# A change to a kernel

A Trainium2 kernel in Tile for eight cores. Each change is traced through the code before it is run; then its result is given, and at the end why.

## The inputs

From the reference program:

~~~python
D_MODEL = 1024
BATCH = 1
SEQ = 256
DEPTH = 1
DEC_BATCH = 1
DEC_SEQ = 4096
PAST_LEN = 512
GRID_W = 64
CHUNK = 128
ROWS_PER_CHUNK = CHUNK // GRID_W
D_MIX = D_MODEL
D_A = D_MIX // 2
D_B = D_MIX - D_A
HEAD_A = 64
H_A = D_A // HEAD_A
H_B = 8
HEAD_B = D_B // H_B
LORA_W = 64
LORA_A = 64
D_IN = 3 * D_A + D_A + 2 * LORA_W + 2 * LORA_A + 3 * D_B
NORM_EPS = 1e-6
GN_EPS = 6.4e-4
DECAY_OFFSET = 0.5
L2_EPS = 1e-12
kernel_name = 'bidir_rwkv7_chunk_gmlp_hybrid_step'
_drawn_inputs = setup_float32
def setup_float32(seed: int = 0) -> dict:
    key = jax.random.key(0)
    ks = jax.random.split(key, 32)
    f32 = jnp.float32
    nrm = lambda k, shape, s: s * jax.random.normal(k, shape, f32)
    st_shape = (DEC_BATCH, DEPTH, H_A, HEAD_A, HEAD_A)
    return {
        'x_prompt': nrm(ks[0], (BATCH, SEQ, D_MODEL), 1.0),
        'x_sample': nrm(ks[1], (DEC_BATCH, DEC_SEQ, D_MODEL), 1.0),
        'c': nrm(ks[2], (DEC_BATCH, D_MODEL), 1.0),
        'state_fwd': nrm(ks[3], st_shape, 1.0),
        'state_bwd': nrm(ks[4], st_shape, 1.0),
        'c_ctx': nrm(ks[5], (D_MODEL,), 1.0),
        'ln_pre': 1.0 + nrm(ks[6], (DEPTH, D_MODEL), 0.05),
        'ln_post': 1.0 + nrm(ks[7], (DEPTH, D_MODEL), 0.05),
        'w_mod': nrm(ks[8], (DEPTH, D_MODEL, 3 * D_MODEL), 0.5 * D_MODEL ** -0.5),
        'b_mod': nrm(ks[9], (DEPTH, 3 * D_MODEL), 0.02),
        'w_in': nrm(ks[10], (DEPTH, D_MODEL, D_IN), D_MODEL ** -0.5),
        'ts_mu': 0.25 + nrm(ks[11], (DEPTH, 2, 3 * D_A), 0.1),
        'w0': nrm(ks[12], (DEPTH, 2, D_A), 0.5),
        'w_up': nrm(ks[13], (DEPTH, 2, LORA_W, D_A), 0.5 * LORA_W ** -0.5),
        'a0': nrm(ks[14], (DEPTH, 2, D_A), 0.2),
        'a_up': nrm(ks[15], (DEPTH, 2, LORA_A, D_A), 0.5 * LORA_A ** -0.5),
        'k_k': 0.85 + nrm(ks[16], (DEPTH, 2, D_A), 0.05),
        'k_a': 1.0 + nrm(ks[17], (DEPTH, 2, D_A), 0.05),
        'r_k': nrm(ks[18], (DEPTH, 2, H_A, HEAD_A), 0.1),
        'gn_w': 1.0 + nrm(ks[19], (DEPTH, D_A), 0.05),
        'gn_b': nrm(ks[20], (DEPTH, D_A), 0.02),
        'sgu_ln_g': 1.0 + nrm(ks[21], (DEPTH, D_B), 0.05),
        'sgu_ln_b': nrm(ks[22], (DEPTH, D_B), 0.02),
        'w_s': nrm(ks[23], (DEPTH, H_B, CHUNK, CHUNK), CHUNK ** -0.5),
        'b_s': 1.0 + nrm(ks[24], (DEPTH, H_B, CHUNK), 0.1),
        'w_out': nrm(ks[25], (DEPTH, D_MIX, D_MODEL), D_MIX ** -0.5),
    }
def setup_float32(seed=0):
    import zlib
    import numpy as np
    out = dict(_drawn_inputs(seed))
    spreads = {}
    factors = {'state_fwd': 8.0,
     'state_bwd': 8.0,
     'ln_post': 3.847,
     'gn_w': 7.265,
     'gn_b': 40.31,
     'sgu_ln_g': 6.514,
     'sgu_ln_b': 36.21,
     'b_s': 3.208,
     'r_k': 3.412}
    for name, (base, spread) in spreads.items():
        noise = np.random.default_rng([zlib.crc32(name.encode()), seed]).standard_normal(out[name].shape)
        drawn = base * np.exp(spread * noise) if base else spread * noise
        out[name] = __import__('jax').numpy.asarray(drawn.astype(out[name].dtype))
    for name, factor in factors.items():
        out[name] = (out[name] * factor).astype(out[name].dtype)
    return out
def setup_inputs():
    return {k: jnp.asarray(v).astype(jnp.bfloat16) for k, v in setup_float32(0).items()}
~~~

## The kernel

This version passes the check below. Parts that the changes do not touch are left out, as marked.

~~~python
import math
import numpy as np
import ml_dtypes
import concourse.bass as bass
import concourse.tile as tile
from concourse import mybir
from concourse.kernels.custom_comms.mesh import tile_mesh_allgather_device
BF = mybir.dt.bfloat16
F32 = mybir.dt.float32
ACT = mybir.ActivationFunctionType
ALU = mybir.AluOpType
EG = [list(range(8))]
L = 546
PO = 514
NC = 9
CK = 64
CDEC = math.exp(-0.5)
def input_shard_spec():
    m = ("core_a", "core_b", "hbm")
    return {"w_mod": (None, None, m), "b_mod": (None, m)}
def _consts():
    P = np.arange(128)
    t = P % 64
    cols = {}
    arrs = []
    off = 0
    def add(name, a):
        nonlocal off
        a = np.asarray(a, np.float32).reshape(128, -1)
        cols[name] = (off, a.shape[1])
        arrs.append(a)
        off += a.shape[1]
    add("ident", np.eye(128))
    c = np.arange(64)
    add("i64", (t[:, None] == c[None, :]))
    lt = (c[None, :] < t[:, None]).astype(np.float32)
    gt = (c[None, :] > t[:, None]).astype(np.float32)
    ge = (c[None, :] >= t[:, None]).astype(np.float32)
    le = (c[None, :] <= t[:, None]).astype(np.float32)
    top = (P < 64)[:, None]
    def vari(a, b):
        return [a, b, np.where(top, a, b)]
    def dbl(a):
        return np.concatenate([a, a], 1)
    add("mN", np.concatenate([dbl(x) for x in vari(-lt, -gt)], 1))
    add("mNT", np.concatenate([dbl(x) for x in vari(-gt, -lt)], 1))
    add("mQ", np.concatenate([dbl(x) for x in vari(ge, le)], 1))
    add("mK", np.concatenate([dbl(x) for x in (-lt, -lt, -gt, -gt, -lt, -gt)], 1))
    blk64 = (P[:, None] // 64 == P[None, :] // 64)
    add("tri", np.concatenate([blk64 & (P[:, None] <= P[None, :]), blk64 & (P[:, None] >= P[None, :])], 1))
    cnt = np.zeros((128, 2, 544))
    tt = np.arange(544)
    cnt[0, 0] = tt % 64 + 1
    cnt[0, 1] = np.where(tt < 512, 64 - tt % 64, 32 - tt % 32)
    add("cnt", cnt)
    add("ones", np.ones((128, 128)))
    blk = (P[:, None] // 64 == P[None, :] // 64).astype(np.float32)
    add("blk", blk)
    add("cen", np.eye(128) - blk / 64)
    sk = np.zeros((128, 8, 16))
    for d in range(2):
        for j in range(4):
            for e in range(2):
                sk[64 * e:64 * e + 64, d * 4 + j, d * 8 + 2 * j + e] = 1
    add("selk", sk)
    sg = np.zeros((128, 4, 8))
    for m in range(4):
        for f in range(2):
            sg[64 * f:64 * f + 64, m, 2 * m + f] = 1 / 64
    add("selg", sg)
    skT = np.zeros((128, 1024))
    for r in range(16):
        skT[r, 64 * r:64 * r + 64] = 1
    add("selkT", skT)
    sgT = np.zeros((128, 512))
    for r in range(8):
        sgT[r, 64 * r:64 * r + 64] = 1
    add("selgT", sgT)
    return np.concatenate(arrs, 1).astype(ml_dtypes.bfloat16), cols
def _flags():
    f = np.ones((8, 4), np.float32)
    f[0, 0] = 0
    f[7, 1] = 0
    f[0, 2] = 0
    f[7, 3] = 0
    return f.astype(ml_dtypes.bfloat16)
def kernel(tc, ins, outs):
    nc = tc.nc
    PE, V, S, G = nc.tensor, nc.vector, nc.scalar, nc.gpsimd
    load = {"a": 0.0, "v": 0.0}
    def ncols(ap):
        n = 1
        for s in ap.shape[1:]:
            n *= s
        return n
    def evac(out, in_, eng=None):
        n = ncols(in_)
        ca, cv = 190 + 0.83 * n, 70 + 1.04 * n
        if eng is None:
            eng = "a" if load["a"] + ca <= load["v"] + cv else "v"
        if eng == "a":
            load["a"] += ca
            return S.copy(out, in_)
        load["v"] += cv
        return V.tensor_copy(out, in_)
    def act(out, in_, func, **kw):
        load["a"] += 200 + 0.83 * ncols(in_)
        return S.activation(out, in_, func, **kw)
    def tt(out, a, b, op=ALU.mult, eng=None, psum=False):
        if eng is G:
            return G.tensor_tensor(out, a, b, op=op)
        load["v"] += 70 + (1.04 if psum else 0.55) * ncols(out)
        return V.tensor_tensor(out, a, b, op=op)
    def mm(out, lhsT, rhs, start=True, stop=True):
        return PE.matmul(out, lhsT, rhs, start=start, stop=stop, skip_group_check=True)
    NOS = mybir.DependencyInfo(mybir.DependencyClass.NoSync, mybir.DependencyReason.DATA)
    def sep(prev):
        w = PE.ldweights(ident[:])
        for p in prev:
            tc.add_manual_dep(w.ins, p.ins.name, NOS, reason="row tiles share a bank")
        return w
    def after(insts, w):
        for p in insts:
            tc.add_manual_dep(p.ins, w.ins.name, NOS, reason="row tiles share a bank")
    xs, xp = ins["x_sample"], ins["x_prompt"]
    w_in, w_out = ins["w_in"], ins["w_out"]
    out_p, out_s, out_f, out_b = outs
    pid = nc.partition_id()
    carr, ccol = _consts()
    ctab = nc.inline_tensor(carr, name="ctab")
    ftab = nc.inline_tensor(_flags(), name="ftab")
    from contextlib import ExitStack
    top = ExitStack()
    pers = top.enter_context(tc.sbuf_pool(name="pers", bufs=1))
    ps = top.enter_context(tc.psum_pool(name="ps", bufs=1))
    def mmt(name="mm"):
        return ps.tile([128, 1024], F32, tag="mm", bufs=4, name=name)
    cst = pers.tile([128, carr.shape[1]], BF, name="cst")
    nc.sync.dma_start(cst[:], ctab[:, :])
    def C(name):
        o, n = ccol[name]
        return cst[:, o:o + n]
    class _I:
        def __getitem__(self, k):
            return C("ident")[k] if k != slice(None) else C("ident")
    ident = _I()
    idn = C("ident")
    i64 = C("i64")
    flg = pers.tile([128, 4], BF, name="flg")
    nc.sync.dma_start(flg[:], ftab[bass.ds(pid, 1), :].to_broadcast([128, 4]))
    epsn = pers.tile([128, 4], F32, name="epsn")
    V.memset(epsn[:, 0:1], 1e-6)
    V.memset(epsn[:, 1:2], 6.4e-4)
    V.memset(epsn[:, 2:3], 1e-12)
    V.memset(epsn[:, 3:4], 4e-6)
    p1 = ExitStack()
    wp = p1.enter_context(tc.sbuf_pool(name="wp", bufs=1))
    hT = wp.tile([128, 8, 548], BF, name="hT")
    eps_ = ExitStack()
    ep = eps_.enter_context(tc.sbuf_pool(name="ep", bufs=1))
    prow = ep.tile([128, 128], BF, name="prow")
    V.memset(prow[:], 0.0)
    R = {}
    nrow = 0
    def ld(name, ap, n):
        nonlocal nrow
        R[name] = nrow
        nc.scalar.dma_start(prow[nrow:nrow + n, :], ap)
        nrow += n
    ld("c", ins["c"].rearrange("o (r p) -> (o r) p", p=128), 8)
    ld("cc", ins["c_ctx"].rearrange("(r p) -> r p", p=128), 8)
    ld("bmod", ins["b_mod"].rearrange("o (r p) -> (o r) p", p=128), 3)
    ld("lnpre", ins["ln_pre"].rearrange("o (r p) -> (o r) p", p=128), 8)
    ld("lnpost", ins["ln_post"].rearrange("o (r p) -> (o r) p", p=128), 8)
    ld("a0", ins["a0"].rearrange("o d (r p) -> (o d r) p", p=128), 8)
    ld("kk", ins["k_k"].rearrange("o d (r p) -> (o d r) p", p=128), 8)
    ld("ka", ins["k_a"].rearrange("o d (r p) -> (o d r) p", p=128), 8)
    ld("rk", ins["r_k"].rearrange("o d (r e) p -> (o d r) (e p)", e=2), 8)
    ld("lng", ins["sgu_ln_g"].rearrange("o (r p) -> (o r) p", p=128), 4)
    for d in range(2):
        ld("mu%d" % d, ins["ts_mu"][:, d, 0:1024].rearrange("o (r p) -> (o r) p", p=128), 8)
    for d in range(2):
        ld("muv%d" % d, ins["ts_mu"][:, d, 1024:1536].rearrange("o (r p) -> (o r) p", p=128), 4)
    ld("gnb", ins["gn_b"].rearrange("o (r p) -> (o r) p", p=128), 4)
    pps = mmt("pps")
    ppsb = pps[:].bitcast(BF)
    PE.transpose(ppsb[:, 0:128], prow[:], idn)
    prm = pers.tile([128, 128], F32, name="prm")
    V.tensor_copy(prm[:], ppsb[:, 0:128])
    def pr(name, i, n=1):
        return prm[:, R[name] + i:R[name] + i + n]
    wm = ep.tile([128, 8, 384], BF, name="wm")
    nc.sync.dma_start(wm[:], ins["w_mod"][0].rearrange("(k p) n -> p k n", p=128))
    thc = ep.tile([128, 16], F32, name="thc")
    S.activation(thc[:], pr("c", 0, 16), ACT.Tanh, scale=0.5)
    sc = ep.tile([128, 8, 2], BF, name="sc")
    V.scalar_tensor_tensor(sc[:].rearrange("p k w -> p w k"), thc[:].rearrange("p (w k) -> p w k", w=2), 1.0,
                           pr("c", 0, 16).rearrange("p (w k) -> p w k", w=2), op0=ALU.add, op1=ALU.mult)
    mps = mmt("mps")
    for j in range(3):
        for k in range(8):
            mm(mps[:, 2 * j:2 * j + 2], wm[:, k, 128 * j:128 * j + 128], sc[:, k, :], start=(k == 0), stop=(k == 7))
    mmine = pers.tile([128, 6], F32, name="mmine")
    for j in range(3):
        V.tensor_scalar(mmine[:, 2 * j:2 * j + 2], mps[:, 2 * j:2 * j + 2], 0.5, pr("bmod", j), op0=ALU.mult, op1=ALU.add)
    mall = pers.tile([128, 8, 6], F32, name="mall")
    tile_mesh_allgather_device(tc, mall[:], mmine[:], "R p f -> S p R f", replica_groups=EG)
    mv = mall[:].rearrange("p r (j w) -> p w (r j)", j=3)
    shift = pers.tile([128, 2, 8], F32, name="shift")
    V.tensor_copy(shift[:], mv[:, :, 0:8])
    asc = pers.tile([128, 2, 8], F32, name="asc")
    V.scalar_tensor_tensor(asc[:], mv[:, :, 8:16], 1.0, pr("lnpre", 0, 8).unsqueeze(1).to_broadcast([128, 2, 8]),
                           op0=ALU.add, op1=ALU.mult)
    gp = pers.tile([128, 2, 8], F32, name="gp")
    tt(gp[:], mv[:, :, 16:24], pr("lnpost", 0, 8).unsqueeze(1).to_broadcast([128, 2, 8]))
    xt = [ep.tile([128, 1024], BF, name="xt%d" % i) for i in range(5)]
    for i in range(4):
        nc.sync.dma_start(xt[i][:], xs[0, bass.ds(pid * 512 + 128 * i, 128), :])
    V.memset(xt[4][:], 0.0)
    nc.sync.dma_start(xt[4][0:32, :], xp[0, bass.ds(pid * 32, 32), :])
    nc.sync.dma_start(xt[4][32:33, :], xp[0, bass.ds((pid * 32 + 255) % 256, 1), :])
    nc.sync.dma_start(xt[4][33:34, :], xp[0, bass.ds((pid * 32 + 32) % 256, 1), :])
    nc.sync.dma_start(xt[4][34:35, :], xs[0, bass.ds((pid * 512 + 4095) % 4096, 1), :])
    nc.sync.dma_start(xt[4][35:36, :], xs[0, bass.ds((pid * 512 + 512) % 4096, 1), :])
    ssq = ep.tile([128, 8], F32, name="ssq")
    xn = []
    for i in range(5):
        junk = ep.tile([128, 1024], BF, tag="junk", bufs=2, name="junk")
        S.activation(junk[:], xt[i][:], ACT.Square, accum_out=ssq[:, i:i + 1])
    rsx = ep.tile([128, 8], F32, name="rsx")
    S.activation(rsx[:, 0:5], ssq[:, 0:5], ACT.Sqrt, scale=1.0 / 1024, bias=epsn[:, 0:1])
    V.reciprocal(rsx[:, 0:5], rsx[:, 0:5])
    for i in range(5):
        t = ep.tile([128, 1024], BF, tag="xn%d" % i, name="xn")
        V.tensor_scalar(t[:], xt[i][:], rsx[:, i:i + 1], None, op0=ALU.mult)
        xn.append(t)
    for k in range(8):
        tp = mmt("tp")
# ... lines 239 to 251 left out
    def wload(name, c0, n):
        t = wp.tile([128, 8, 512], BF, tag="win", bufs=3, name="win")
        nc.sync.dma_start(t[:, :, 0:n], w_in[0, :, c0:c0 + n].rearrange("(k p) n -> p k n", p=128))
        wpieces[name] = t
    def proj(wfn):
        pt = mmt("pj")
        for k in range(8):
            mm(pt[:, 0:512], wfn(k), hT[:, k, 0:512], start=(k == 0), stop=(k == 7))
            mm(pt[:, 512:548], wfn(k), hT[:, k, 512:548], start=(k == 0), stop=(k == 7))
        return pt
    def c1(name, j):
        return lambda k: wpieces[name][:, k, 128 * j:128 * j + 128]
    mu = [[None] * 12 for _ in range(3)]
    muc = wp.tile([128, 3, 12], F32, name="muc")
# ... lines 266 to 270 left out
    def mkdg(base):
        dg = wp.tile([128, 12, 128], BF, tag="dg", bufs=2, name="dg")
        for i in range(12):
            a, b = i % 3, base + i // 3
            G.tensor_scalar(dg[:, i, :], idn, muc[:, a, b:b + 1], 0.0, op0=ALU.mult, op1=ALU.add)
        return dg
    act_p = ExitStack()
    rkvp = act_p.enter_context(tc.sbuf_pool(name="rkvp", bufs=1))
    rT = rkvp.tile([128, 4, L], BF, name="rT")
    kT = rkvp.tile([128, 4, L], BF, name="kT")
    vT = pers.tile([128, 4, L], BF, name="vT")
    def shifted(dst, dg, j, wfn):
        pt = proj(wfn)
        pre = wp.tile([128, 548], BF, tag="pre", bufs=2, name="pre")
        evac(pre[:], pt[:, 0:548])
        st = mmt("st")
        for a, o in ((2, 1), (0, 0), (1, 2)):
            mm(st[:, 0:512], dg[:, 3 * j + a, :], pre[:, o:o + 512], start=(a == 2), stop=(a == 1))
            mm(st[:, 512:546], dg[:, 3 * j + a, :], pre[:, o + 512:o + 546], start=(a == 2), stop=(a == 1))
        evac(dst[:, j, :], st[:, 0:L])
# ... lines 291 to 297 left out
    wup = wp.tile([128, 2, 512], BF, name="wup")
    aup = wp.tile([128, 2, 512], BF, name="aup")
    w0r = wp.tile([128, 2, 512], BF, name="w0r")
# ... lines 301 to 307 left out
    twd = wp.tile([128, L], BF, name="twd")
    act(twd[:], pt[:, 1:547], ACT.Tanh)
    pt = proj(c1("lo", 1))
    adT = wp.tile([128, L], BF, name="adT")
    evac(adT[:], pt[:, 1:547])
    tok = [(128 * i, 128) for i in range(4)] + [(PO, 32)]
    dgr = mkdg(0)
    for j in range(4):
# ... lines 316 to 323 left out
    dps = ExitStack()
    dp = dps.enter_context(tc.sbuf_pool(name="dp", bufs=1))
    sqk = dp.tile([128, 4, L], BF, tag="tha", name="sqk")
    tt(sqk[:], kT[:], kT[:])
    kkp = wp.tile([128, 8], F32, name="kkp")
    V.tensor_tensor(kkp[:], pr("kk", 0, 8), pr("kk", 0, 8), op=ALU.mult)
    k2s = wp.tile([128, 8, 16], BF, name="k2s")
    tt(k2s[:], C("selk").rearrange("p (a b) -> p a b", a=8), kkp[:].unsqueeze(2).to_broadcast([128, 8, 16]))
    kkrow = wp.tile([16, 1024], BF, name="kkrow")
    nc.scalar.dma_start(kkrow[:], ins["k_k"].rearrange("o d n -> o (d n)").to_broadcast([16, 1024]))
    sTk = wp.tile([16, 1024], BF, name="sTk")
# ... lines 335 to 339 left out
    rs16 = wp.tile([16, L], F32, name="rs16")
    act(rs16[:], pt[0:16, 0:L], ACT.Sqrt, bias=epsn[0:16, 2:3])
    V.reciprocal(rs16[:], rs16[:])
    rs16b = wp.tile([16, L], BF, name="rs16b")
    V.tensor_copy(rs16b[:], rs16[:])
    KR = pers.tile([128, 2, 4, 2, 576], BF, name="KR")
    BK = pers.tile([128, 2, 4, 2, 576], BF, name="BK")
    for t in (KR, BK):
        G.memset(t[:, :, :, :, 544:576], 0.0)
    GC = pers.tile([128, 2, 4, NC], F32, name="GC")
    rkd = rkvp.tile([128, 2, 4, L], BF, name="rkd")
    kac = wp.tile([128, 2, 8], F32, name="kac")
    V.tensor_scalar(kac[:, 0, :], pr("ka", 0, 8), 0.5, None, op0=ALU.mult)
    V.tensor_scalar(kac[:, 1, :], pr("ka", 0, 8), -0.5, 1.0, op0=ALU.mult, op1=ALU.add)
    a0h = wp.tile([128, 8], F32, name="a0h")
    V.tensor_scalar(a0h[:], pr("a0", 0, 8), 0.5, None, op0=ALU.mult)
    def s16(ap):
        return ap.rearrange("p j (c t) -> p j c t", t=64)
    for d in range(2):
        tha = dp.tile([128, 4, L], BF, tag="tha", name="tha")
        fk = dp.tile([128, 4, L], BF, tag="fk", name="fk")
        kk = dp.tile([128, 4, L], BF, tag="kk", name="kk")
        E = dp.tile([128, 4, NC, 65], BF, tag="E", name="E")
        ei = dp.tile([128, 4, 544], BF, tag="ei", name="ei")
        th = dp.tile([128, 5, 512], BF, tag="th", name="th")
        for i, (t0, n) in enumerate(tok):
            pt = mmt("lw")
            mm(pt[0:n, 0:512], twd[:, t0:t0 + n], wup[:, d, :], start=True, stop=False)
            mm(pt[0:n, 0:512], C("ones")[:, 0:n], w0r[:, d, :], start=False, stop=True)
            act(th[0:n, i, :], pt[0:n, 0:512], ACT.Tanh, scale=0.5)
# ... lines 370 to 413 left out
    mixT = pers.tile([128, 8, L], BF, name="mixT")
    rkb = wp.tile([128, 8, 128], BF, name="rkb")
    tt(rkb[:], C("blk").unsqueeze(1).to_broadcast([128, 8, 128]), pr("rk", 0, 8).unsqueeze(2).to_broadcast([128, 8, 128]))
    sza = pers.tile([128, 4, L], BF, name="sza")
    bon = pers.tile([128, 4, L], BF, name="bon")
    def silu2(dst, pt):
        t = wp.tile([128, L], BF, tag="tz", bufs=2, name="tz")
        act(t[:], pt[:, 1:547], ACT.Tanh, scale=0.5)
        load["v"] += 70 + 1.04 * L
        V.scalar_tensor_tensor(dst, t[:], 1.0, pt[:, 1:547], op0=ALU.add, op1=ALU.mult)
# ... lines 424 to 433 left out
    wst = wp.tile([128, 8, 128], BF, name="wst")
    wsTs = wp.tile([128, 8, 128], BF, name="wsTs")
# ... lines 436 to 441 left out
    wsp = wp.tile([32, 8, 128], BF, name="wsp")
    nc.scalar.dma_start(wsp[:], ins["w_s"][0, :, bass.ds((pid * 32) % 128, 32), :].rearrange("g p q -> p g q"))
    wsTp = wp.tile([128, 8, 32], BF, name="wsTp")
    pt = mmt("wt2")
# ... lines 446 to 449 left out
    bsr = wp.tile([128, 8, 128], BF, name="bsr")
    bsp = wp.tile([128, 8, 32], BF, name="bsp")
    G.memset(bsr[:], 0.0)
    G.memset(bsp[:], 0.0)
    nc.scalar.dma_start(bsr[0:1], ins["b_s"][:, :, :])
    nc.scalar.dma_start(bsp[0:1], ins["b_s"][:, :, bass.ds((pid * 32) % 128, 32)])
    lnb = wp.tile([128, 512], BF, name="lnb")
    nc.scalar.dma_start(lnb[:], ins["sgu_ln_b"][:, :].to_broadcast([128, 512]))
    Cs = wp.tile([128, 4, 128], BF, name="Cs")
    Cp = wp.tile([128, 4, 32], BF, name="Cp")
# ... lines 460 to 470 left out
    vn = wp.tile([128, 5, 512], BF, name="vn")
    mvs = wp.tile([128, 5, 2], F32, name="mvs")
    for i, (t0, n) in enumerate([(1 + 128 * i, 128) for i in range(4)] + [(515, 32)]):
        pt = mmt("vb")
        for k in range(8):
            mm(pt[0:n, 0:512], hT[:, k, t0:t0 + n], wpieces["vb"][:, k, :], start=(k == 0), stop=(k == 7))
        st6 = wp.tile([128, 6], F32, tag="st6", bufs=2, name="st6")
        V.bn_stats(st6[0:n], pt[0:n, 0:512])
        V.bn_aggr(mvs[0:n, i, :], st6[0:n])
        rs = wp.tile([128, 1], F32, tag="rs1", bufs=2, name="rs")
# ... lines 481 to 484 left out
    vmine = nc.dram_tensor("vmine", [32, 512], BF)
    vall = nc.dram_tensor("vall", [8, 32, 512], BF)
    nc.sync.dma_start(vmine[:, :], vn[0:32, 4, :])
    tile_mesh_allgather_device(tc, vall[:, :, :], vmine[:, :], replica_groups=EG)
    vnp = wp.tile([128, 512], BF, name="vnp")
    nc.sync.dma_start(vnp[:], vall[:, :, :].rearrange("r t c -> (r t) c")[bass.ds((pid // 4) * 128, 128), :])
    for ct in range(4):
        uz = wp.tile([128, L], BF, tag="uz", bufs=2, name="uz")
# ... lines 493 to 501 left out
        sg = wp.tile([128, 544], BF, tag="sg", bufs=2, name="sg")
# ... lines 503 to 510 left out
    lps = ExitStack()
    late = lps.enter_context(tc.sbuf_pool(name="late", bufs=1))
    yac = late.tile([128, 4, 544], F32, name="yac")
    RP = late.tile([128, 2, 4, 544], BF, name="RP")
    GSm = late.tile([128, 2, 2, 4, 128], BF, name="GSm")
    gps = ExitStack()
    gp_ = gps.enter_context(tc.sbuf_pool(name="gp_", bufs=1))
    mN, mNT, mQ = (C(n).rearrange("p (v n) -> p v n", v=3) for n in ("mN", "mNT", "mQ"))
    mK = C("mK").rearrange("p (v s n) -> p v s n", v=3, s=2)
    def gt(shape, tag, bufs=2):
        return gp_.tile(shape, BF, tag=tag, bufs=bufs, name=tag)
# ... lines 522 to 530 left out
    for i in range(5):
# ... lines 532 to 537 left out
        else:
            G.memset(t[:], 0.0)
            for s in range(2):
                for j in range(4):
                    mm(pt[64 * s:64 * s + 32, 128 * j:128 * j + 128], vT[:, j, PO:PO + 32], idn)
                evac(t[64 * s:64 * s + 32].rearrange("p j e n -> p (j e n)"), pt[64 * s:64 * s + 32, 0:512])
        vA.append(t)
    H2 = [slice(0, 64), slice(64, 128)]
    seen = set()
    state = [SP0[:, 0], SP0[:, 1]]
    def hgroup(tile_i, dd, P0):
        prompt = tile_i == 4
        ds = [0, 1] if prompt else [dd, dd]
        cols = [512, 512] if prompt else [128 * tile_i, 128 * tile_i + 64]
        va = vA[tile_i]
        mv_ = 2 if prompt else dd
        cs_ = [slice(c, c + 64) for c in cols]
        UN = [(f, e, jj) for e in range(2) for f in range(2) for jj in range(2)]
# ... lines 556 to 559 left out
        for j in range(4):
            f, jj = j % 2, j // 2
            for s in range(2):
                for e in range(2):
                    r, cc, d = H2[e], cs_[s], ds[s]
                    mm(vx[H2[s], e, :, f, jj, :], BK[r, d, j, 0, cc], KR[r, d, j, :, cc])
                    mm(vy[H2[s], e, 0, f, jj, :], KR[r, d, j, 0, cc], BK[r, d, j, 0, cc])
                    mm(vy[H2[s], e, 1, f, jj, :], BK[r, d, j, 1, cc], KR[r, d, j, 1, cc])
        nA = gt([128, 2, 2, 4, 64], "nA")
        qk = gt([128, 2, 2, 2, 4, 64], "qk")
        def fe(ap):
            return ap.rearrange("p e f jj n -> p f e (jj n)")
        def du(ap):
            return ap.rearrange("p f (e jj) n -> p f e (jj n)", e=2)
        def mb(m):
            return m.unsqueeze(1).unsqueeze(1).to_broadcast([128, 2, 2, 128])
# ... lines 576 to 580 left out
        def level(src, kX, kT, kXT, lev):
# ... lines 582 to 587 left out
            for p in range(2):
                if lev < 5:
                    views.append(q[p][:, 0:768].rearrange("p (k u n) -> p k u n", k=3, u=4))
                else:
                    views.append(q5[:, 512 * p:512 * p + 256].rearrange("p (u n) -> p u n", u=4).unsqueeze(1))
            first = {}
            def go(p, h, bank, out, lhsT, rhs):
                k_ = (p, h, bank)
                mm(out, lhsT, rhs, start=k_ not in first, stop=True)
                first[k_] = 1
            for h in range(2):
                for u in range(4):
                    for p in range(2):
                        P = H2[p]
                        v = views[p]
                        o = H2[h]
                        X, XT = src[P, h, kX, u, :] if kX is not None else None, src[P, h, kXT, u, :]
# ... lines 605 to 633 left out
        for j in range(4):
            f, jj = j % 2, j // 2
            for s in range(2):
                for e in range(2):
                    r, cc, d = H2[e], cs_[s], ds[s]
                    mm(va_[H2[f], e, s, jj, :], KR[r, d, j, 0, cc], BK[r, d, j, 1, cc])
        nAk = gt([128, 2, 4, 64], "nAk")
        tt(nAk[:].rearrange("p s (e jj) n -> p e s (jj n)", e=2), va_.rearrange("p e s jj n -> p e s (jj n)"),
# ... lines 642 to 657 left out
        for j in range(4):
            f, jj = j % 2, j // 2
            for s in range(2):
                mm(vc[H2[f], s, jj, :], KR[:, ds[s], j, 0, cs_[s]], idn)
        kA = gt([128, 2, 2, 128], "kA")
        evac(kA[:].rearrange("p s jj n -> p (s jj n)"), qc[:, 0:512])
# ... lines 664 to 697 left out
        else:
            rh = KR[:, dd, :, 1, cols[0]:cols[0] + 128].rearrange("p (jj f) n -> p f jj n", f=2)
            tt(Rb[:].rearrange("p f jj s n -> p f jj (s n)"), rh, vk[:, :, 0].rearrange("p f jj s n -> p f jj (s n)"), op=ALU.subtract, psum=True)
        for hh in range(2):
            r = H2[hh]
            tt(P0[r, :, :, :, r].rearrange("p f jj s n -> p f (jj s) n"),
               idn[r, r].unsqueeze(1).unsqueeze(1).to_broadcast([64, 2, 4, 64]),
               vk[r, :, 1].rearrange("p f jj s n -> p f (jj s) n"), op=ALU.subtract, psum=True)
        zA = gt([128, 2, 2, 4, 64], "zA")
        tt(zA[:].rearrange("p f k u n -> p f (k u n)"), qk[:, :, 1].rearrange("p f k u n -> p f (k u n)"),
           q2[:].rearrange("p (f n) -> p f n", f=2), op=ALU.add, psum=True)
        yield
        q = mmt("h")
        vh = q[:].rearrange("p (s x) -> p s x", s=2)[:, :, 0:256].rearrange("p s (j n) -> p s j n", j=4)
        for e in range(2):
            for j in range(4):
                f, jj = j % 2, j // 2
                for s in range(2):
                    mm(vh[H2[e], s, j, :], zA[H2[s], f, 1, 2 * e + jj, :], va[H2[s], j, e, :])
        H = gt([128, 2, 4, 64], "H")
        evac(H[:].rearrange("p s j n -> p s (j n)"), q[:].rearrange("p (s x) -> p s x", s=2)[:, :, 0:256])
        py = mmt("y")
        vyy = py[:].rearrange("p (s a j n) -> p s a j n", s=2, a=2, j=4)
        m1 = []
        for e in range(2):
            for j in range(4):
                f, jj = j % 2, j // 2
                for s in range(2):
                    m1.append(mm(vyy[H2[e], s, 0, j, :], va[H2[s], j, e, :], zA[H2[s], f, 0, 2 * e + jj, :], start=(j == 0), stop=False))
        yield
        pc = mmt("ch")
        SPg = gt([128, 2, 4, 128], "SPg%d" % dd)
        start_st = {}
        order = [0, 1] if prompt or dd == 0 else [1, 0]
        for k, s in enumerate(order):
            d = ds[s]
            pv = pc[:, 512 * k:512 * k + 512].rearrange("p (j n) -> p j n", j=4)
            cur_st = SP0[:, d] if prompt else state[d]
            m1.append(mm(pv[:, :, 0:64], idn, H[:, s], start=True, stop=False))
            for j in range(4):
                f, jj = j % 2, j // 2
                m1.append(mm(pv[:, j, :], P0[:, f, jj, s, :], cur_st[:, j, :], start=False, stop=True))
            start_st[s] = cur_st
            ch = 8 if prompt else 2 * tile_i + s
            last = (not prompt) and k == 1 and tile_i == (3 if dd == 0 else 0)
            dst = GSm[:, 1, d] if prompt else GSm[:, 0, d] if last else SPg[:, k]
            tt(dst, pv, GC[:, d, :, ch].unsqueeze(2).to_broadcast([128, 4, 128]), psum=True)
            if not prompt:
                state[d] = dst
            if k == 0:
                yield
        prev = m1
        for e in range(2):
            w = sep(prev)
            r = H2[e]
            curm = []
            for s in range(2):
                for j in range(4):
                    f, jj = j % 2, j // 2
                    for a in range(2):
                        curm.append(mm(vyy[r, s, a, j, :], start_st[s][r, j, 64 * a:64 * a + 64], Rb[r, f, jj, s, :], start=False, stop=True))
            after(curm, w)
            prev = curm
        if prompt:
            evac(yac[:, :, 512:544], vyy[:, 0, 0, :, 0:32])
            tt(yac[:, :, 512:544], yac[:, :, 512:544], vyy[:, 1, 0, :, 0:32], op=ALU.add, psum=True)
            for s in range(2):
                evac(RP[:, s, :, 512:544], vyy[:, s, 1, :, 0:32])
        else:
            ya = yac[:, :, cols[0]:cols[0] + 128].rearrange("p j (s n) -> p s j n", s=2)
            if tile_i in seen:
                tt(ya, ya, vyy[:, :, 0], op=ALU.add, psum=True)
            else:
                seen.add(tile_i)
                evac(ya, vyy[:, :, 0])
            evac(RP[:, dd, :, cols[0]:cols[0] + 128].rearrange("p j (s n) -> p s j n", s=2), vyy[:, :, 1])
        yield
    for gs in ([hgroup(4, 0, P0s[2])],) + tuple([hgroup(i, 0, P0s[0]), hgroup(3 - i, 1, P0s[1])] for i in range(4)):
        live = list(gs)
        while live:
            for g_ in list(live):
                try:
                    next(g_)
                except StopIteration:
                    live.remove(g_)
    GSx = late.tile([128, 2, 2, 4, 128], BF, name="GSx")
    gfl = GSm[:].rearrange("p a d j n -> p (a d j) n")
    gxl = GSx[:].rearrange("p a d j n -> p (a d j) n")
    V.tensor_copy(gxl[:, :, 0:64], gfl[:, :, 0:64])
    pt = mmt("pst")
    pb = pt[:].bitcast(BF)[:, 0:1024].rearrange("p (u n) -> p u n", n=64)
    prev = []
    for hh in range(2):
        r = slice(64 * hh, 64 * hh + 64)
        w = sep(prev) if hh else None
        cur = [PE.transpose(pb[r, u, :], gfl[r, u, 64:128], idn[r, r]) for u in range(16)]
        if w is not None:
            after(cur, w)
        prev = cur
    evac(gxl[:, :, 64:128], pb)
    gps.close()
    xps = ExitStack()
    xpp = xps.enter_context(tc.sbuf_pool(name="xpp", bufs=1))
    wo = xpp.tile([128, 8, 1024], BF, name="wo")
    nc.scalar.dma_start(wo[:], w_out[0].rearrange("(k p) n -> p k n", p=128))
    GSa = xpp.tile([128, 8, 2048], BF, name="GSa")
    tile_mesh_allgather_device(tc, GSa[:], GSx[:].rearrange("p a d j n -> p (a d j n)"), "R p f -> S p R f", replica_groups=EG)
    ga = GSa[:].rearrange("p r (a d j n) -> p r a d j n", a=2, d=2, j=4)
    hist = xpp.tile([128, 9, 2, 2, 4, 64], BF, name="hist")
    G.memset(hist[:, 0, 1], 0.0)
    s0 = xpp.tile([64, 2, 8, 64], BF, name="s0")
    for d, nm in ((0, "state_fwd"), (1, "state_bwd")):
        nc.scalar.dma_start(s0[:, d], ins[nm][0, 0].rearrange("h v k -> v h k"))
    pt = mmt("s0")
    pb = pt[:].bitcast(BF)[:, 0:512].rearrange("p (d j n) -> p d j n", d=2, j=4)
    for d in range(2):
        for j in range(4):
            PE.transpose(pb[:, d, j, :], s0[:, d, 2 * j:2 * j + 2, :].rearrange("v h k -> v (h k)"), idn[0:64, 0:64])
    V.tensor_copy(hist[:, 0, 0], pb)
    for i in range(8):
        pt = mmt("pf")
        pv = pt[:].rearrange("p (a d j n) -> p a d j n", a=2, d=2, j=4)
        prev = []
        for ph in range(2):
            w = sep(prev) if ph else None
            cur = []
            for a in range(2):
                e = (a + ph) % 2
                r = slice(64 * e, 64 * e + 64)
                for d in range(2):
                    rr = i if d == 0 else 7 - i
                    for j in range(4):
                        cur.append(mm(pv[r, a, d, j, :], ga[r, rr, a, d, j, 64:128], hist[r, i, a, d, j, :], start=True, stop=True))
            if w is not None:
                after(cur, w)
            prev = cur
        for d in range(2):
            rr = i if d == 0 else 7 - i
            tt(hist[:, i + 1, :, d], pv[:, :, d], ga[:, rr, :, d, :, 0:64], op=ALU.add, psum=True)
    pt = mmt("fs")
    pb = pt[:].bitcast(BF)[:, 0:1024].rearrange("p (d j n) -> p d j n", d=2, j=4)
    for d in range(2):
        for j in range(4):
            PE.transpose(pb[0:64, d, j, :], hist[:, 8, 1, d, j, :], idn)
    fin = xpp.tile([64, 2, 8, 64], BF, name="fin")
    V.tensor_copy(fin[:].rearrange("p d (j e) n -> p d j (e n)", e=2), pb[0:64])
    nc.scalar.dma_start(out_f[0, 0].rearrange("h v k -> v h k"), fin[:, 0])
    nc.scalar.dma_start(out_b[0, 0].rearrange("h v k -> v h k"), fin[:, 1])
    sbd = xpp.tile([128, 2, 2, 4, 128], BF, name="sbd")
    G.memset(sbd[:], 0.0)
    vpid = nc.vector.partition_id()
    for hh in range(2):
        r = slice(64 * hh, 64 * hh + 64)
        V.tensor_copy(sbd[r, 0, :, :, r], hist[r, bass.ds(vpid, 1), :, 0].rearrange("p o a j n -> p (o a) j n"))
        V.tensor_copy(sbd[r, 1, :, :, r], hist[r, bass.ds(7 - vpid, 1), :, 1].rearrange("p o a j n -> p (o a) j n"))
    y = xpp.tile([128, 4, L], BF, name="y")
    G.memset(y[:, :, 512:514], 0.0)
    for m in range(4):
        pt = mmt("yc")
        for d in range(2):
            mm(pt[:, 0:512], sbd[:, d, 0, m, :], RP[:, d, m, 0:512], start=(d == 0), stop=(d == 1))
            mm(pt[:, 512:544], sbd[:, d, 1, m, :], RP[:, d, m, 512:544], start=(d == 0), stop=(d == 1))
        tt(y[:, m, 0:512], yac[:, m, 0:512], pt[:, 0:512], op=ALU.add, psum=True)
        tt(y[:, m, PO:PO + 32], yac[:, m, 512:544], pt[:, 512:544], op=ALU.add, psum=True)
    yc = xpp.tile([128, 4, L], BF, name="yc")
    sq = xpp.tile([128, 4, L], BF, name="sq")
    vtf = mmt("vt")
    for m in range(4):
        pt = mmt("cn")
        mm(pt[:, 0:512], C("cen"), y[:, m, 0:512])
        mm(pt[:, 512:L], C("cen"), y[:, m, 512:L])
        evac(yc[:, m, :], pt[:, 0:L])
        tt(sq[:, m, :], yc[:, m, :], yc[:, m, :])
        sg_ = C("selg").rearrange("p (m n) -> p m n", m=4)[:, m, :]
        mm(vtf[0:8, 0:512], sg_, sq[:, m, 0:512], start=(m == 0), stop=(m == 3))
        mm(vtf[0:8, 512:L], sg_, sq[:, m, 512:L], start=(m == 0), stop=(m == 3))
    r8 = xpp.tile([8, L], F32, name="r8")
    S.activation(r8[:], vtf[0:8, 0:L], ACT.Sqrt, bias=epsn[0:8, 1:2])
    V.reciprocal(r8[:], r8[:])
    r8b = xpp.tile([8, L], BF, name="r8b")
    V.tensor_copy(r8b[:], r8[:])
    gnr = xpp.tile([8, 512], BF, name="gnr")
    nc.scalar.dma_start(gnr[:], ins["gn_w"][:, :].to_broadcast([8, 512]))
    sTg = xpp.tile([8, 512], BF, name="sTg")
    tt(sTg[:], C("selgT")[0:8, :], gnr[:])
    for m in range(4):
        pt = mmt("rb")
        mm(pt[:, 0:512], sTg[:, 128 * m:128 * m + 128], r8b[:, 0:512])
        mm(pt[:, 512:L], sTg[:, 128 * m:128 * m + 128], r8b[:, 512:L])
        tt(yc[:, m, :], yc[:, m, :], pt[:, 0:L], psum=True)
        tt(yc[:, m, :], yc[:, m, :], sza[:, m, :])
        tt(mixT[:, m, :], yc[:, m, :], bon[:, m, :], op=ALU.add)
    gbc = xpp.tile([128, 2, 1024], BF, name="gbc")
    for w_ in range(2):
        pt = mmt("gb")
        for k in range(8):
            dgt = xpp.tile([128, 128], BF, tag="dgt", bufs=2, name="dgt")
            V.tensor_scalar(dgt[:], idn, gp[:, w_, k:k + 1], None, op0=ALU.mult)
            mm(pt[:, 128 * k:128 * k + 128], C("ones"), dgt[:])
        evac(gbc[:, w_], pt[:])
    omine = nc.dram_tensor("omine", [544, 1024], BF)
    oall = nc.dram_tensor("oall", [8, 544, 1024], BF)
    for i, (t0, n) in enumerate(tok):
        w_ = 0 if i < 4 else 1
        pt = mmt("op")
        for kt in range(8):
            for hh in range(2):
                mm(pt[0:n, 512 * hh:512 * hh + 512], mixT[:, kt, t0:t0 + n], wo[:, kt, 512 * hh:512 * hh + 512], start=(kt == 0), stop=(kt == 7))
        junk = xpp.tile([128, 1024], BF, tag="junk", bufs=2, name="junk")
        rr = xpp.tile([128, 1], F32, tag="rr", bufs=2, name="rr")
        S.activation(junk[0:n], pt[0:n, :], ACT.Square, accum_out=rr[0:n])
        S.activation(rr[0:n], rr[0:n], ACT.Sqrt, scale=1.0 / 1024, bias=epsn[0:n, 3:4])
        V.reciprocal(rr[0:n], rr[0:n])
        ot = xpp.tile([128, 1024], BF, tag="ot", bufs=2, name="ot")
        V.scalar_tensor_tensor(ot[0:n], pt[0:n, :], rr[0:n], gbc[0:n, w_], op0=ALU.mult, op1=ALU.mult)
        xr = xpp.tile([128, 1024], BF, tag="xr", bufs=2, name="xr")
        nc.sync.dma_start(xr[0:n, :], xs[0, bass.ds(pid * 512 + t0, n), :] if i < 4 else xp[0, bass.ds(pid * 32, 32), :])
        tt(ot[0:n], ot[0:n], xr[0:n, :], op=ALU.add)
        nc.sync.dma_start(omine[128 * i:128 * i + n, :], ot[0:n])
    tile_mesh_allgather_device(tc, oall[:, :, :], omine[:, :], replica_groups=EG)
    for r in range(8):
        nc.sync.dma_start(out_s[0, 512 * r:512 * r + 512, :], oall[r, 0:512, :])
        nc.scalar.dma_start(out_p[0, 32 * r:32 * r + 32, :], oall[r, 512:544, :])
    xps.close()
    lps.close()
    top.close()
~~~

## The check

Each version is built for the chip and then run in the instruction-level simulator with its race detector on. The run must end, and the outputs must be finite and agree with the reference within bounds. A version can fail by a data race, a semaphore race, a deadlock, NaN or inf, wrong values, a read of memory that it has not written, or a refusal by the build. The simulator fills memory that was never written with NaN and refuses most reads of bytes that still belong to an earlier tile. Tile gives a tile its slot at its first write; tiles of one tag take their slots in the order in which the code first writes them, while other ready work may be reordered; a deadlock over slots is found when the kernel is built.

## Change 1, to the kernel above

~~~diff
--- before.py
+++ after.py
@@ -5,6 +5,7 @@
 import concourse.tile as tile
 from concourse import mybir
 from concourse.kernels.custom_comms.mesh import tile_mesh_allgather_device
+from concourse.libnrt import PhysicalAddress, get_dma_mask_from_physical, logical_to_physical_core_id
 BF = mybir.dt.bfloat16
 F32 = mybir.dt.float32
 ACT = mybir.ActivationFunctionType
@@ -895,29 +896,45 @@
             V.tensor_scalar(dgt[:], idn, gp[:, w_, k:k + 1], None, op0=ALU.mult)
             mm(pt[:, 128 * k:128 * k + 128], C("ones"), dgt[:])
         evac(gbc[:, w_], pt[:])
-    omine = nc.dram_tensor("omine", [544, 1024], BF)
-    oall = nc.dram_tensor("oall", [8, 544, 1024], BF)
+    land = [nc.dram_tensor("land%d" % i, [8, n, 1024], BF) for i, (t0, n) in enumerate(tok)]
+    ots = []
     for i, (t0, n) in enumerate(tok):
         w_ = 0 if i < 4 else 1
         pt = mmt("op")
         for kt in range(8):
             for hh in range(2):
                 mm(pt[0:n, 512 * hh:512 * hh + 512], mixT[:, kt, t0:t0 + n], wo[:, kt, 512 * hh:512 * hh + 512], start=(kt == 0), stop=(kt == 7))
-        junk = xpp.tile([128, 1024], BF, tag="junk", bufs=2, name="junk")
+        xr = xpp.tile([128, 1024], BF, tag="xr", bufs=2, name="xr")
+        nc.sync.dma_start(xr[0:n, :], xs[0, bass.ds(pid * 512 + t0, n), :] if i < 4 else xp[0, bass.ds(pid * 32, 32), :])
+        junk = xpp.tile([128, 1024], BF, tag="junk", bufs=1, name="junk")
         rr = xpp.tile([128, 1], F32, tag="rr", bufs=2, name="rr")
         S.activation(junk[0:n], pt[0:n, :], ACT.Square, accum_out=rr[0:n])
         S.activation(rr[0:n], rr[0:n], ACT.Sqrt, scale=1.0 / 1024, bias=epsn[0:n, 3:4])
         V.reciprocal(rr[0:n], rr[0:n])
-        ot = xpp.tile([128, 1024], BF, tag="ot", bufs=2, name="ot")
+        ot = xpp.tile([128, 1024], BF, tag="ot%d" % i, name="ot")
         V.scalar_tensor_tensor(ot[0:n], pt[0:n, :], rr[0:n], gbc[0:n, w_], op0=ALU.mult, op1=ALU.mult)
-        xr = xpp.tile([128, 1024], BF, tag="xr", bufs=2, name="xr")
-        nc.sync.dma_start(xr[0:n, :], xs[0, bass.ds(pid * 512 + t0, n), :] if i < 4 else xp[0, bass.ds(pid * 32, 32), :])
         tt(ot[0:n], ot[0:n], xr[0:n, :], op=ALU.add)
-        nc.sync.dma_start(omine[128 * i:128 * i + n, :], ot[0:n])
-    tile_mesh_allgather_device(tc, oall[:, :, :], omine[:, :], replica_groups=EG)
-    for r in range(8):
-        nc.sync.dma_start(out_s[0, 512 * r:512 * r + 512, :], oall[r, 0:512, :])
-        nc.scalar.dma_start(out_p[0, 32 * r:32 * r + 32, :], oall[r, 512:544, :])
+        ots.append(ot)
+    with tc.collective(replica_groups=EG, shared_outs=[l[:, :, :] for l in land], sems=5) as cc:
+        for arm in tc.SwitchCoreId([mybir.EngineType.Pool]):
+            rank = arm.logical % 8
+            base = arm.logical - rank
+            phys = [logical_to_physical_core_id(base + r, arm.node_id_4) for r in range(8)]
+            masks = [get_dma_mask_from_physical(p, phys[0]) for p in phys]
+            pa = PhysicalAddress.from_phys(phys[0], node_id=arm.node_id_4)
+            for i, (t0, n) in enumerate(tok):
+                cc.remote_dma(land[i][rank, :, :], ots[i][0:n, :], remote_sem=cc.sems[i], pid=pa.pnc, routing_id=pa.rid,
+                              dma_engine_mask=masks[rank])
+            if rank == 0:
+                for i in range(5):
+                    cc.wait_inc(cc.sems[i], sum(m.bit_count() for m in masks), acquire=[land[i][:, :, :]])
+    for i, (t0, n) in enumerate(tok):
+        if i < 4:
+            for h in range(2):
+                (nc.sync, nc.scalar)[h].dma_start(
+                    out_s[0].rearrange("(r t) c -> r t c", r=8)[4 * h:4 * h + 4, t0:t0 + n, :], land[i][4 * h:4 * h + 4, :, :])
+        else:
+            nc.scalar.dma_start(out_p[0].rearrange("(r t) c -> r t c", r=8), land[i][:, :, :])
     xps.close()
     lps.close()
     top.close()
~~~

### Trace

1. The hunks, in order.
   - Imports: three helpers for physical core ids and DMA masks.
   - `omine` and `oall` go. `land[0..3]` are DRAM [8,128,1024] and `land[4]` is [8,32,1024]. `ots` is a Python list.
   - `xr` and its load move ahead of `junk`. Tag and `bufs=2` stay.
   - `junk` goes from two slots to one. `ot` goes from one tag with two slots to five tags, `ot0` to `ot4`.
   - The store to `omine`, the all-gather and the sixteen output copies go.
   - A collective with five semaphores sends each `ots[i]` to `phys[0]`. Only rank 0 executes `wait_inc`.
   - Nine copies move `land` to `out_s` and `out_p`, on every core.

2. Space first, because five `ot` tiles stay live. All figures are bytes per partition, rounded to 32.
   - `pers`: cst has 5536 bf16 columns = 11072; flg 32, epsn 32, prm 512, mmine 32, mall 192, shift/asc/gp 192. That is 12064. With vT 4384, KR 18432, BK 18432, GC 288, mixT 8736, sza 4384 and bon 4384, it reaches 71104.
   - `late`: yac 8704, RP 8704, GSm 4096, GSx 4096 = 25600.
   - `xpp`: wo 16384, GSa 32768, hist 18432, s0 2048, fin 2048, sbd 4096, y/yc/sq 13152, r8 2208, r8b 1120, gnr 1024, sTg 1024, gbc 4096, dgt 512 = 98912. The tail adds junk 2048, rr 64, xr 4096 and ot 10240, giving 115360.
   - The printed total is 71104 + 25600 + 115360 = 212064. The Trainium skill on SBUF gives about 208 KiB usable. The margin is about 800 bytes.
   - The old tail used 4096 for each of junk, ot and xr, so growth is 4096. A second `junk` slot would give 214112 and exceed the limit, so the reduction matters. Tiles in the left-out parts (SP0, P0s, anything more in `pers` or `late`) are partly left out: level. The printed total fits, with little room.

3. Slots. Can `junk` with one slot block? At i=0 Square writes it and nothing reads it. At i=1 the next Square, on the same engine, takes the slot after the release. No later instruction needs two `junk` tiles, so there is no cycle. `xr` at i=2 waits for the final `tt` of i=0, which depends only on i=0 work. At i=4 it waits for i=2. The `ot` tags are used once each, so no `ot` waits for a slot that the collective alone could free. This closes on `tag="ot%d" % i`.

4. The moved load. `xr[0:n]` is written by its DMA before `tt(ot[0:n], ot[0:n], xr[0:n, :])` reads it. At i=0 the rows are pid*512 to +127. At i=3 they start at pid*512+384. At i=4 the source is 32 prompt rows at pid*32. The dependency is on the tile, so moving the statement removes no wait.

5. PSUM. `pt` is still 4 KiB, two banks, with `bufs=4`. Its readers are Square and `scalar_tensor_tensor`, as earlier. Both finish with `pt` before `ots.append(ot)`, so the delayed send holds no bank. The output operand of the vector instruction remains SBUF bf16.

6. Source of each send: `ots[i][0:n, :]` against `land[i][rank, :, :]`. For i=0 to 3 both are 128 by 1024, and for i=4 both are 32 by 1024. Ranks 0 and 7 address slabs 0 and 7. Senders write disjoint slabs, so two cores never target the same bytes. Both sides are bf16, and SBUF to DRAM is a legal DMA route. Only rows 0 to 31 of `ots[4]` are written, and only those are sent.

7. Can the wait on rank 0 pass before data land? The Trainium skill on DMA says each participating engine's last descriptor increments the semaphore strongly ordered after that engine's data, and that intermediate counts prove nothing. The target is `sum(m.bit_count() for m in masks)`, with `masks[r]` made for sender r to `phys[0]`. The sender uses `masks[rank]`, the same table entry. For chunk 0 the target is the total of all eight masks, so each engine of all eight senders must report. Chunk 4 gives the same total on `cc.sems[4]`. Since each chunk owns a semaphore, a later chunk cannot fill an earlier count.

8. Could the wait stay short of its target? Rank 0 sends to itself in the same loop, so its own mask counts too. All eight arms run all five sends before any wait, and the waits depend on no later send. The issue is on Pool in each case. No cyclic wait follows. The masks' actual values are not printed; sender and receiver take them from the same function.

9. Is the first write to rank 0's `land` ordered against a local access? No instruction reads or writes `land` before the collective. Its reads follow the `acquire=[land[i][:, :, :]]` on rank 0. The local send source is an input of `cc.remote_dma`, so its release follows that access. An early arrival from a fast peer finds DRAM that nobody else uses.

10. Output indexing. `out_s[0]` becomes [8,512,1024]. For i=0, h=0 it writes ranks 0 to 3, t 0 to 127; for i=3, h=1 it writes ranks 4 to 7, t 384 to 511. The eight copies cover 4096 rows once. `out_p[0]` becomes [8,32,1024], and the i=4 copy covers all 256 rows. `t0=514` is not used as an output index. The two queues write disjoint halves and need no mutual order. The four-row outer dimension may limit engine use but not addresses.

11. What does rank 3 read? Its sends go to `phys[0]`, no core sends to rank 3, and its arm has no `wait_inc`. Its own `land` therefore holds the fill value when the nine copies read it. The same holds for ranks 1 to 7. In the old code every core received `oall`. Is this the failure? It is if the check reads outputs of those cores, or flags a plain copy from unwritten DRAM. Neither is settled by the printed lines: `land` is declared in `shared_outs`, the copies do no arithmetic, and the gather is deliberately addressed to rank 0 in both destination and wait. On rank 0 every byte is written.

12. Weighing. Rank 0 has complete data, exact counts, disjoint destinations and unchanged arithmetic. The narrow margin is the second risk. The riskiest new access is the copy out of `land`: `if rank == 0` with its full-count wait closes it for rank 0, and leaves ranks 1 to 7 copying unwritten data. The forecast is a pass on the reading that rank 0 supplies the result. If that reading is wrong, the unwritten reads on the other seven cores fail first, on every schedule.

Verdict before the run: it passes the check (chance of passing: 57 in 100).

### Result

The version produced NaN or inf.

~~~text
concourse.bass_interp.WorkerFailure: Worker process crashed during simulation: 5 (exit code 1), 6 (exit code 1)
Worker 5 raised bass_rust.NonfiniteError: land0 has 524288 nan elements, 100%
(The other workers' errors are in this exception's `raised`, and on stderr.)
~~~

## Trying a fix

Step 11 found it: workers 5 and 6 copy `land0`, which only `phys[0]` receives. The 524288 NaN elements are 4*128*1024, one unwritten half-copy. A repair can deliver every chunk to each copying core and announce that receiver's count; guarding copies would leave seven cores' outputs unwritten.

~~~diff
--- before.py
+++ after.py
@@ -921,12 +921,12 @@
             base = arm.logical - rank
             phys = [logical_to_physical_core_id(base + r, arm.node_id_4) for r in range(8)]
-            masks = [get_dma_mask_from_physical(p, phys[0]) for p in phys]
-            pa = PhysicalAddress.from_phys(phys[0], node_id=arm.node_id_4)
+            masks = [get_dma_mask_from_physical(p, phys[rank]) for p in phys]
             for i, (t0, n) in enumerate(tok):
-                cc.remote_dma(land[i][rank, :, :], ots[i][0:n, :], remote_sem=cc.sems[i], pid=pa.pnc, routing_id=pa.rid,
-                              dma_engine_mask=masks[rank])
-            if rank == 0:
-                for i in range(5):
-                    cc.wait_inc(cc.sems[i], sum(m.bit_count() for m in masks), acquire=[land[i][:, :, :]])
+                for dest in phys:
+                    pa = PhysicalAddress.from_phys(dest, node_id=arm.node_id_4)
+                    cc.remote_dma(land[i][rank, :, :], ots[i][0:n, :], remote_sem=cc.sems[i], pid=pa.pnc, routing_id=pa.rid,
+                                  dma_engine_mask=get_dma_mask_from_physical(phys[rank], dest))
+            for i in range(5):
+                cc.wait_inc(cc.sems[i], sum(m.bit_count() for m in masks), acquire=[land[i][:, :, :]])
     for i, (t0, n) in enumerate(tok):
         if i < 4:
~~~

Each core now receives eight disjoint slabs per chunk, and its wait totals the masks of exactly those eight sender-to-receiver pairs, so all nine copies read written data. No buffer or semaphore is added. The new risks are forty sends per arm instead of five and routes or masks for destinations other than `phys[0]`, which have not been tried. The helpers take any destination by their arguments, so a pass is the likelier outcome. Chance of passing: 72 in 100.

The patched version passed the check.

The pass confirms that each rank now receives the bytes that it copies, with matching counts. The patch cures the fault and was not run on a chip. It gives up the addressing to rank 0 alone: every arm issues forty sends instead of five. The pass does not show that the outputs of ranks 1 to 7 are needed.

## Why change 1 failed

The check's own text decides the case: memory that was never written holds NaN, and reading it can fail the version, here even by a plain copy. No order of events matters, because on ranks 1 to 7 no data ever comes. Before the change, the all-gather filled `oall` on every core ahead of the output copies.

On a chip these copies would move stale bytes on ranks 1 to 7 while rank 0 holds the full result, so only the checker objects (not run).

The trace in hindsight. Step 11 found the unwritten reads, then asked whether the check "flags a plain copy from unwritten DRAM" and said "Neither is settled by the printed lines". The check's text settles that one. That "the copies do no arithmetic" and that `land` is in `shared_outs` excuse nothing; neither writes a byte on rank 3. Step 12 turned this certain read into a pass by reasoning that only rank 0's result counts. The patched version fills every rank, so its pass leaves that premise open; even if true, it would not excuse the reads.

Step 8 speaks of sends before "any wait", as though `cc.wait_inc` ran on Pool. By default it executes nothing and holds no engine; this core's later reads and writes of the `acquire` buffers wait for the count, and the join pads the other arms' counts up to the largest. Step 7's count is sound.

Step 2's printed total comes before the tiles in the left-out lines; a second `junk` slot would exceed the limit. The risk did not show: this build reached simulation, and the patched version leaves those tiles unchanged.

To carry over. When an all-gather is replaced by sends to one rank, check for each other rank who writes the landing buffer before any instruction there reads it. A plain copy out of it counts as a read in this check.
